# A change to a kernel

A Trainium2 kernel in raw Bass. Each change is traced through the code before it is run; then its result is given, and at the end why.

## The inputs

From the reference program:

~~~python
D_MODEL = 1024
BATCH = 1
SEQ = 256
DEPTH = 2
ATTN_HEADS = 8
ATTN_HEAD_DIM = 64
ATTN_WIDTH = ATTN_HEADS * ATTN_HEAD_DIM
IDX_HEADS = 4
IDX_HEAD_DIM = 64
MAX_TOPK = 256
Q_BLOCK = 128
HGRN_HEADS = 4
HGRN_KEY_DIM = 128
HGRN_VAL_DIM = 128
HGRN_F_WIDTH = HGRN_HEADS * HGRN_KEY_DIM
HGRN_WIDTH = HGRN_HEADS * HGRN_VAL_DIM
HGRN_CHUNK = 64
D_FF = -(-8 * D_MODEL // (3 * 256)) * 256
ROPE_THETA = 10000.0
EPS = 1e-6
IN_WIDTHS = (ATTN_WIDTH, ATTN_WIDTH, ATTN_WIDTH,
             IDX_HEADS * IDX_HEAD_DIM, IDX_HEAD_DIM, IDX_HEADS,
             HGRN_F_WIDTH, HGRN_F_WIDTH, HGRN_WIDTH, HGRN_WIDTH,
             D_MODEL, D_MODEL)
D_IN = sum(IN_WIDTHS)
DEPTH_2 = 1
D_MIX = D_MODEL
ATTN_WIDTH_2 = D_MIX // 2
HEAD_DIM = 64
N_HEADS = ATTN_WIDTH_2 // HEAD_DIM
CONV_WIDTH = D_MIX - ATTN_WIDTH_2
CONV_GROUPS = CONV_WIDTH // HEAD_DIM
CONV_K = 31
D_IN_2 = 3 * ATTN_WIDTH_2 + N_HEADS + 2 * CONV_WIDTH
D_FF_2 = int(math.ceil((8 * D_MODEL / 3) / 256) * 256)
def setup_inputs(seed=0):
    out = dict(first_inputs(seed))
    for name, value in second_inputs(seed + 1).items():
        if name != "x":
            out[name + "_2"] = value
    return out
def setup_inputs(seed=0):
    import zlib
    import numpy as np
    out = dict(_drawn_inputs(seed))
    spreads = {}
    factors = {'norm_mix': 4.07,
     'norm_ffn': 4.4,
     'q_norm': 8.0,
     'k_norm': 8.0,
     'hgrn_norm': 8.0,
     'hgrn_lower_bound': 6.234,
     'conv_b_2': 64.0,
     'conv_ln_g_2': 37.312,
     'conv_ln_b_2': 200.0,
     'mix_pre_g_2': 13.019,
     'mix_post_g_2': 34.224,
     'ffn_pre_g_2': 27.312,
     'ffn_post_g_2': 36.6,
     'ada_b_2': 4.0}
    for name, (base, spread) in spreads.items():
        noise = np.random.default_rng([zlib.crc32(name.encode()), seed]).standard_normal(out[name].shape)
        drawn = base * np.exp(spread * noise) if base else spread * noise
        out[name] = __import__('jax').numpy.asarray(drawn.astype(out[name].dtype))
    for name, factor in factors.items():
        out[name] = (out[name] * factor).astype(out[name].dtype)
    return out
~~~

## The kernel

This version passes the check below. Parts that the changes do not touch are left out, as marked.

~~~python
import math
from contextlib import ExitStack
import numpy as np
import concourse.bass as bass
from concourse import mybir
F32 = mybir.dt.float32
F32R = mybir.dt.float32r
I32 = mybir.dt.int32
U8 = mybir.dt.uint8
ALU = mybir.AluOpType
ACT = mybir.ActivationFunctionType
AX = mybir.AxisListType.X
P = 128
D = 1024
T = 256
NT = T // P
KC = D // P
DH = 64
H = 8
IH = 4
TOPK = 64
RH = 4
CH = 64
FF = 2816
FS = FF // 256
CONV_K = 31
SCALE = DH ** -0.5
EPS = 1e-6
NEG = -1e30
TAKEN = -3e38
LEVELS = (1, 2, 4, 8, 16, 32, 64)
LEVEL_UNITS = (1, 1, 0, 1, 0, 1, 0, 0)
RAW = 6
SPL = 3
UC = 256
COLS = {}
# ... lines 37 to 40 left out
NPAR = sum(n for _, n in COLS.values())
CCOLS = {"ident": (0, 128), "vis": (128, 256), "inv": (384, 32), "eps": (416, 1)}
NCON = 417
W_AQ, W_AK, W_AV, W_IQ, W_IK, W_HQ, W_HF, W_HI, W_HG, W_GA, W_GB = (
    0, 512, 1024, 1536, 1792, 1860, 2372, 2884, 3396, 3908, 4932)
IKW = DH + IH
V_Q, V_K, V_V, V_F, V_VAL, V_GATE = 0, 512, 1024, 1536, 1544, 2056
PADW = T + CONV_K - 1
def ffn_units(b):
    out = []
    for i in range(FS):
        out += [("gate", b, i, UC * i, UC), ("up", b, i, FF + UC * i, UC)]
        if i:
            out.append(("down", b, i - 1, 0, 0))
    out.append(("down", b, FS - 1, 0, 0))
    return out
# ... lines 57 to 60 left out
        for name, w, kind, n in (("aq", W_AQ, "tw", 2), ("ak", W_AK, "tw", 2), ("av", W_AV, "tw", 2),
                                 ("hf", W_HF, "fm", 2), ("hq", W_HQ, "fm", 2), ("hg", W_HG, "fm", 2),
                                 ("ga", W_GA, "fm", 2), ("hi", W_HI, "tw", 2)):
# ... lines 64 to 69 left out
    for name, w, kind in (("gate0", V_GATE, "fm"), ("val0", V_VAL, "fm"), ("f", V_F, "fm"),
                          ("q0", V_Q, "fm"), ("q1", V_Q + UC, "fm"), ("k0", V_K, "fm"), ("k1", V_K + UC, "fm"),
                          ("v0", V_V, "tm"), ("v1", V_V + UC, "tm"),
                          ("gate1", V_GATE + UC, "fm"), ("val1", V_VAL + UC, "fm")):
# ... lines 74 to 77 left out
UNITS = plan_units()
U0 = {b: min(n for n, u in enumerate(UNITS) if u[1] == b) for b in range(3)}
UOUT = {b: min(n for n, u in enumerate(UNITS) if u[:2] == ("out", b)) for b in range(3)}
UFF = {b: min(n for n, u in enumerate(UNITS) if u[:2] == ("gate", b)) for b in range(3)}
ADA_LAYER = 12
ADA_STEP = (1, 2, 3, 4, 5, 5, 6, 7, 8, 9, 9, 10)
ADA_AFTER = {UFF[b] + n: ADA_LAYER * b + j for b in range(2)
             for j, n in enumerate((3, 6, 11, 14, 17, 20, 23, 24, 26, 29, 32, 35))}
def dmas_of(m):
    return 2 if UNITS[m][0] == "merge" else 1
LANDED = []
for _m in range(len(UNITS)):
    LANDED.append((LANDED[_m - RAW] if _m >= RAW else 0) + 16 * dmas_of(_m))
def scaled_after(u):
    return u[1] < 2 and (u[2] in ("ix0", "ix1", "aq0", "aq1", "ak0", "ak1") or u[0] in ("gate", "up") and u[2] < 2)
def shifted(u):
    return u[1] == 2 and (u[2] in ("gate0", "val0") or u[0] in ("gate", "up") and u[2] == 0)
def first_half(u):
    return u[0] == "tw" and u[2][-1] == "0"
def evac_engine(u):
    kind, b, name = u[:3]
    if kind == "up":
        return "gu"
    if kind == "merge" or (kind == "out" and b < 2) or (kind == "gate" and scaled_after(u)) or name in ("val0", "val1", "f") or shifted(u):
        return "dve"
    return None if kind == "down" or first_half(u) else "act"
def plan_banks():
    count, bank, last, out = {"act": 0, "dve": 0, "gu": 0}, 0, {}, []
    for u in UNITS:
        e = evac_engine(u)
        banks, free = [], []
        if e:
            count[e] += 1
        if u[0] == "tw" and e:
            banks = out[-1][0]
            for x in banks:
                last[x] = (e, count[e])
        elif e or first_half(u):
            for _ in range(2 if u[0] in ("merge", "tw") or shifted(u) else 1):
                banks.append(bank)
                if bank in last:
                    free.append(last[bank])
                bank = (bank + 1) % 4
            for x in banks if e else []:
                last[x] = (e, count[e])
        out.append((banks, free, count[e] if e else 0))
    return out
BANKS = plan_banks()
def build(nc, a, out):
    base = (nc.sbuf_base + 31) // 32 * 32
    def at(name, shape, dt, off_kb):
        return nc.alloc_sbuf_tensor_at(name, shape, dt, offset=base + int(off_kb * 1024))[:]
    raw = [at(f"raw{i}", [P, 2048], F32, 8 * i) for i in range(RAW)]
    wh = [at(f"w_hi{i}", [P, 2048], F32R, 48 + 8 * i) for i in range(SPL)]
    wl = [at(f"w_lo{i}", [P, 2048], F32R, 72 + 8 * i) for i in range(SPL)]
    xT = at("xT", [P, KC, T], F32, 96)
    hh = at("h_hi", [P, KC, T], F32R, 104)
    hl = at("h_lo", [P, KC, T], F32R, 112)
    hn = at("h_norm", [P, KC, T], F32, 120)
    rel = at("rel", [P, IH, T], F32, 120)
    ytm = at("y_tm", [P, NT, 512], F32, 120)
    scr = at("scratch", [P, RH, T], F32, 124)
    rs = at("rstd", [P, T], F32, 198)
    xg_h = at("x_gained_hi", [P, KC, T], F32R, 167)
    xg_l = at("x_gained_lo", [P, KC, T], F32R, 175)
    xs_h = at("x_shifted_hi", [P, KC, T + 2], F32R, 166.5)
    xs_l = at("x_shifted_lo", [P, KC, T + 2], F32R, 174.75)
    q_tm = at("q_tm", [P, NT, 512], F32, 128)
# ... lines 146 to 169 left out
    AT = at("AT", [P, RH, 3, P], F32, 167)
# ... lines 171 to 185 left out
    sg = [at(f"silu_g{i}", [P, 512], F32, 183 + 2 * i) for i in range(2)]
    gu = at("gu", [P, 512], F32, 187)
# ... lines 188 to 200 left out
    def small(name, shape, dt=F32):
        t = nc.alloc_sbuf_tensor_at(name, shape, dt, offset=top[0])[:]
        top[0] += (int(np.prod(shape[1:])) * (1 if dt == U8 else 4) + 31) // 32 * 32
        return t
# ... lines 205 to 230 left out
    def pc(name, i=0, n=1):
        o = COLS[name][0] + i
        return par[:, o:o + n]
    S = [nc.alloc_psum_tensor(f"stream{i}", [P, 512], F32)[:] for i in range(4)]
    A = [nc.alloc_psum_tensor(f"steps{i}", [P, 512], F32)[:] for i in range(4)]
    sem = nc.alloc_semaphore
    class Event:
        def __init__(self, name, n=1):
            self.sem, self.n, self.seen = sem(name), n, 0
        def at(self, b, i=0):
            return self.sem, b * self.n + i + 1
        def upto(self, b):
            return self.sem, (b + 1) * self.n
    class Lane:
        def __init__(self, name):
            self.sem, self.count, self.last = sem(name), 0, None
        def step(self):
            self.count += 1
            self.last = (self.sem, self.count)
            return self.sem, 1
        def mark(self, event):
            event.seen += 1
            self.last = (event.sem, event.seen)
            return event.sem, 1
# ... lines 255 to 257 left out
    def lo_at(m):
        return split_lo, m + 1
    ada_summed, ada_done = sem("ada_summed"), sem("ada_done")
    evac = {"act": sem("evac_by_act"), "dve": sem("evac_by_dve")}
    x_in = [sem(f"x_in{j}") for j in range(4)]
    gains_in, par_in, out_done = sem("gains_in"), sem("params_in"), sem("out_done")
    ones_set, cact_set = Event("ones_set"), Event("cact_set")
    rope_arg, rope_trig, lb_exp, lb_set, lb_max = (Event(n) for n in ("rope_arg", "rope_trig", "lb_exp", "lb_set", "lb_max"))
    n_sq, n_ms, n_rs, n_hn, n_hi, n_lo = (Event(n, k) for n, k in (
        ("norm_squares", 4), ("norm_sum", 1), ("norm_rstd", 1), ("norm_out", 4), ("norm_hi", 4), ("norm_lo", 4)))
    n_fold, p_fold = Event("norm_squares_folded", 4), Event("post_squares_folded", 4)
    p_sq, p_ms, p_rs = Event("post_squares", 4), Event("post_sum"), Event("post_rstd")
    x_hi, x_lo, n_rt, rt_set = Event("x_gained_hi", 4), Event("x_gained_lo", 4), Event("rstd_turned"), Event("rstd_of_token_set")
    sg_silu, d_part = Event("gate_silu_set", 2), Event("down_part", 3)
    x_new = Event("x_updated", 4)
    y_copied = Event("y2_copied", 4)
    x2_new = Event("x2_updated", 4)
    ada_out = Event("ada_evacuated")
    ada_unit = (U0[1] + 4, U0[2] + 2)
    ada_bank = [BANKS[m][0][0] for m in ada_unit]
    gains_set = Event("gains_set")
    sh_hi, sh_lo, v_sig, g_silu = (Event(n) for n in ("shift_hi", "shift_lo", "value_gate_set", "shifted_silu_set"))
    i_rot, i_t, iT_set = Event("index_rotated", 2), Event("index_transposed", 2), Event("index_T_set", 2)
    s_mm, s_relu, s_used, s_sel = (Event(n, k) for n, k in (
# ... lines 282 to 295 left out
    f_gu, f_hi, f_lo = Event("gu_set", FS), Event("gu_hi_set", FS), Event("gu_lo_set", FS)
    evac["gu"] = f_gu.sem
# ... lines 298 to 304 left out
    def name_of(m):
        return UNITS[m][2]
    def unit(b, name):
        return next(m for m, u in enumerate(UNITS) if u[1] == b and u[2] == name and u[0] in ("tm", "tw", "fm"))
    def ncols(m):
        return {"down": UC, "merge": UC}.get(UNITS[m][0], UNITS[m][4])
    def held(m):
        return 2048 if UNITS[m][0] in ("down", "merge") else (4 if UNITS[m][0] == "tw" else KC) * ncols(m)
    def bank(m, i=0):
        return S[BANKS[m][0][i]]
    def evacuated(m):
        return evac[evac_engine(UNITS[m])], BANKS[m][2]
    HEAD_ORDER = (0, 2, 1, 3, 4, 6, 5, 7)
    conv_bank = bank(UOUT[2] + 3)
    def logit_bank(B, h):
        c = (h // 2) % 2
        return B[h % 2 + 2 * (h // 4)][:, T * c:T * c + T]
    def pair_bank(i, g):
        return A[2 * ((i + 1) % 2) + g].rearrange("p (c t q) -> p c t q", c=2, t=NT)
    def pair_free(b, i, g):
        if i < 0:
            return r_diag.at(b, g)
        return r_free.at(b, 2 * i + g) if i < 5 else r_copy.at(b, 2 * (i - 5) + g)
    def heads(ap, n):
        return ap.rearrange("p t (h d) -> p t h d", h=n)
    def block_cols(w, b, c, n):
        return w[b].rearrange("(k p) n -> p k n", p=P)[:, :, c:c + n]
    def load_ada(sp, i):
        b, j = i // ADA_LAYER, i % ADA_LAYER
        if j == 0:
            sp.wait_ge(unit_done, UOUT[b])
            sp.wait_ge(*g_lo.at(b, 3))
        if i >= 2:
            sp.wait_ge(ada_summed, i - 1)
        sp.dma_start(ada_raw[i % 2].rearrange("p (k n) -> p k n", n=UC), block_cols(a["ada_w_2"], 0, UC * i, UC))\
            .then_inc(ada_landed[i % 2], 16)
# ... lines 341 to 344 left out
        kind, b, name, c, w = UNITS[m]
# ... lines 346 to 380 left out
    def _(pe):
        cur = [0]
        def three(dst, w_h, w_l, x_h, x_l, start, stop):
            pe.matmul(dst, w_h, x_h, start=start, stop=False, skip_group_check=True)
            pe.matmul(dst, w_h, x_l, start=False, stop=False, skip_group_check=True)
            return pe.matmul(dst, w_l, x_h, start=False, stop=stop, skip_group_check=True)
        def merge_half(m, half):
            hi = wh[m % SPL].rearrange("p (k n) -> p k n", k=KC)
            lo = wl[m % SPL].rearrange("p (k n) -> p k n", k=KC)
            x_h, x_l = (yh_h, yh_l) if half else (ya_h, ya_l)
            for n in range(2):
                for k in range(4):
                    ws = (slice(None), 4 * half + k, slice(P * n, P * n + P))
                    mm = three(bank(m, half)[:, T * n:T * n + T], hi[ws], lo[ws], x_h[:, k, :], x_l[:, k, :], k == 0, k == 3)
            return mm
        def first_merges(b):
            m = cur[0]
            cur[0] += 2
            pe.wait_ge(*a_lo.upto(b))
            for i in range(2):
                pe.wait_ge(*lo_at(m + i))
                for e, c in BANKS[m + i][1]:
                    pe.wait_ge(evac[e], c)
                merge_half(m + i, 0)
            pe.wait_ge(*r_lo.at(b))
            for i in range(2):
                merge_half(m + i, 1).then_inc(unit_done, 1)
        def stream(count, before=None, between=None):
            for _ in range(count):
# ... lines 410 to 419 left out
                for e, c in BANKS[m][1]:
                    pe.wait_ge(evac[e], c)
                if m in ada_unit:
                    pe.wait_ge(*ada_out.at(0, b - 1))
                wait = dict(before or {})
                by_pair = bool(wait)
                before = None
                h_h, h_l = (xg_h, xg_l) if scaled_after(UNITS[m]) else (xs_h, xs_l) if shifted(UNITS[m]) else (hh, hl)
                def in_order(n_out, n_in):
                    order = [(n, k) for n in range(n_out) for k in range(n_in)]
                    return sorted(order, key=lambda x: x[1] // 2) if by_pair else order
                def ready(k):
                    for x in wait.pop(k, ()):
                        pe.wait_ge(*x)
# ... lines 434 to 445 left out
                        ts = slice(P * t, P * t + P)
                        ready(k0 + k)
                        dst = bank(m, t)[:, 0:w]
                        pe.matmul(dst, h_h[:, k0 + k, ts], hi[:, k, :], start=k0 + k == 0, stop=False)
                        pe.matmul(dst, h_l[:, k0 + k, ts], hi[:, k, :], start=False, stop=False)
                        mm = pe.matmul(dst, h_h[:, k0 + k, ts], lo[:, k, :], start=False, stop=k0 + k == KC - 1)
                elif kind == "merge":
                    for half in range(2):
                        mm = merge_half(m, half)
                elif kind == "down":
                    ready(0)
                    g_h, g_l = gu_h[name % 2], gu_l[name % 2]
                    pe.wait_ge(*f_lo.at(b, name))
                    for n in range(KC):
                        for k in range(2):
                            ws = (slice(None), k, slice(P * n, P * n + P))
                            mm = three(A[n // 2][:, T * (n % 2):T * (n % 2) + T], hi[ws], lo[ws], g_h[:, k, :],
                                       g_l[:, k, :], name == 0 and k == 0 and n % 2 == 0,
                                       name == FS - 1 and k == 1)
# ... lines 465 to 480 left out
        def modulation(b):
            for e, c in BANKS[ada_unit[b]][1]:
                pe.wait_ge(evac[e], c)
            pe.wait_ge(ada_summed, ADA_LAYER * (b + 1))
            for j in range(2 * ADA_LAYER):
                mm = pe.matmul(S[ada_bank[b]][:, j:j + 1], ada_sum[:, j // 2, P * (j % 2):P * (j % 2) + P], ones[:, 0:1],
                               start=True, stop=True)
            mm.then_inc(ada_done, 1)
        def norm_sum(ni):
            for j in range(4):
                pe.wait_ge(*n_fold.at(ni, j))
                mm = pe.matmul(A[0][:, 0:T], ones, hn[:, 2 * j, :], start=j == 0, stop=j == 3)
            mm.then_inc(n_ms.sem, 1)
        def square_sum(ni, j):
            pe.wait_ge(*n_sq.at(ni, j))
            for k in (2 * j, 2 * j + 1):
                mm = pe.matmul(A[0][:, 0:T], ones, hn[:, k, :], start=k == 0, stop=k == KC - 1)
            if j == 3:
                mm.then_inc(n_ms.sem, 1)
        def post_sum(i):
            if i:
                pe.wait_ge(*y_copied.at(0, 0))
            for j in range(4):
                pe.wait_ge(*p_fold.at(i, j))
                mm = pe.matmul(A[0][:, 0:T], ones, hn[:, 2 * j, :], start=j == 0, stop=j == 3)
            mm.then_inc(p_ms.sem, 1)
        def normed(ni, pairs=range(4)):
            return {2 * j: [n_lo.at(ni, j)] for j in pairs}
        def gained(ni, pairs=range(4)):
            return {2 * j: [x_lo.at(ni, j)] for j in pairs}
        def transposes(dst_banks, src, ev, chunks):
            for c in range(chunks):
                for t in range(NT):
                    mm = pe.transpose(dst_banks[c // 2][:, T * (c % 2) + P * t:T * (c % 2) + P * t + P],
                                      src[:, t, P * c:P * c + P], ident)
                if c % 2 == 1 or chunks == 1:
                    mm.then_inc(ev.sem, 1)
        def attend(b, qt, free):
            n_s = P * (qt + 1)
            qs = slice(P * qt, P * qt + P)
            B = A
# ... lines 522 to 560 left out
        def last_chunk():
            for e, c in BANKS[UOUT[2] + 3][1]:
                pe.wait_ge(evac[e], c)
            pe.wait_ge(*evacuated(unit(2, "val1")))
            for j in range(CONV_K):
                if j % 8 == 0:
                    pe.wait_ge(*c_diag.at(0, j // 8))
                mm = pe.matmul(conv_bank[:, 0:T], diag[j], upad[:, 3, j:j + T], start=j == 0, stop=j == CONV_K - 1)
            mm.then_inc(c_tap.sem, 1)
        def out_block(m, k, n, x_h, x_l, kk):
            ws = (slice(None), k, slice(P * n, P * n + P))
            hi = wh[m % SPL].rearrange("p (k n) -> p k n", k=KC)
            lo = wl[m % SPL].rearrange("p (k n) -> p k n", k=KC)
            return three(bank(m)[:, T * n:T * n + T], hi[ws], lo[ws], x_h[:, kk, :], x_l[:, kk, :], k == 0 and n == 0,
                         k == KC - 1)
# ... lines 576 to 593 left out
        def feed_forward(b):
            if b == 2:
                pe.wait_ge(*sh_lo.at(1))
                stream(1, gained(5), between=lambda j: square_sum(5, j))
                stream(1)
                stream(3 * FS - 2, normed(5))
                return
            stream(1, gained(2 * b + 1))
            norm_sum(2 * b + 1)
            stream(1)
            pe.wait_ge(*n_rs.at(2 * b + 1))
            stream(3)
            stream(3 * FS - 5, normed(2 * b + 1))
# ... lines 607 to 750 left out
    def _(act):
        lane = Lane("act_lane")
# ... lines 753 to 758 left out
        def f(out_, in_, func, **kw):
            return act.activation(out_, in_, func, **kw)
        def split(m):
            if m >= len(UNITS):
                return
            act.wait_ge(landed[m % RAW], LANDED[m])
            if m >= SPL:
                act.wait_ge(unit_done, m - SPL + 1)
            n = held(m)
            f(wh[m % SPL][:, 0:n], raw[m % RAW][:, 0:n], ACT.Copy).then_inc(split_hi, 1)
        def step():
            cur[0] += 1
        def split_ahead():
            split(cur[0] - 1 + SPL)
        def tick(n=1):
            for _ in range(n):
                step()
                split_ahead()
        def here():
            return cur[0] - 1
        def emptied():
            lane.last = (evac["act"], BANKS[here()][2])
            return evac["act"], 1
        def unit_in(m=None):
            act.wait_ge(unit_done, (here() if m is None else m) + 1)
        def b2(m):
            return bank(m).rearrange("p (c t) -> p c t", c=2)
        def rstd(dst, src, n, ev_in, ev_out, load=True):
            if load:
                act.preload_act_table_set("natural_log_exp_and_others")
            act.wait_ge(*ev_in)
            f(dst, src, ACT.Ln, scale=1.0 / n, bias=eps[0:dst.shape[0], :]).then_inc(*lane.step())
            act.wait_ge(*lane.last)
            f(dst, dst, ACT.Exp, scale=-0.5).then_inc(*lane.mark(ev_out))
        def shift_hi(i):
            f(xs_h[:, :, T:T + 2], mod[:, 3 * i, :].unsqueeze(2).broadcast_to([P, KC, 2]), ACT.Copy).then_inc(*lane.mark(sh_hi))
        def shifted_in(dst, m, func, event):
            act.wait_ge(*evacuated(m))
            for c in range(2):
                ins = f(dst[:, c, :], dst[:, c, :], func, bias=sbias[:, 0, c:c + 1])
                ins.then_inc(*(lane.mark(event) if c else lane.step()))
        def gained_hi(ni, g, j):
            dst = xg_h if ni < 4 else xs_h[:, :, 0:T]
            for k in (2 * j, 2 * j + 1):
                ins = f(dst[:, k, :], xT[:, k, :], ACT.Copy, scale=g(k))
                ins.then_inc(*(lane.mark(x_hi) if k % 2 else lane.step()))
        def square(ni, j):
            f(hn[:, 2 * j:2 * j + 2, :], xT[:, 2 * j:2 * j + 2, :], ACT.Square).then_inc(*lane.mark(n_sq))
        def normed_hi(ni):
            for j in range(4):
                act.wait_ge(*n_hn.at(ni, j))
                if ni < 4:
                    f(hh[:, 2 * j:2 * j + 2, :], hn[:, 2 * j:2 * j + 2, :], ACT.Copy).then_inc(*lane.mark(n_hi))
                else:
                    for k in (2 * j, 2 * j + 1):
                        ins = f(hh[:, k, :], hn[:, k, :], ACT.Identity, bias=mod[:, 3 * (ni - 4), k:k + 1])
                        ins.then_inc(*(lane.mark(n_hi) if k % 2 else lane.step()))
        def post(i, src):
            for j in range(4):
                ins, ready, ev = src(j)
                if j == 3:
                    act.preload_act_table_set("natural_log_exp_and_others")
                act.wait_ge(*ready)
                f(hn[:, 2 * j:2 * j + 2, :], ins, ACT.Square).then_inc(*lane.mark(p_sq))
                f(y2[:, 2 * j:2 * j + 2, :], ins, ACT.Copy).then_inc(*(ev or lane.mark(y_copied)))
                if ev:
                    lane.last = (ev[0], BANKS[UOUT[2] + j][2])
# ... lines 826 to 828 left out
        def attend(b, qt):
            n_s = P * (qt + 1)
            B = A
# ... lines 832 to 841 left out
            for i in range(n_b):
                act.wait_ge(*a_pt.at(b, (0, 2)[qt] + i))
                if qt == 0:
                    dst = prT[:, 4 * i:4 * i + 4, 0, :]
                else:
                    dst = prT[:, 2 * i:2 * i + 2, :, :].rearrange("p h s q -> p (h s) q")
                f(dst, B[i].rearrange("p (n q) -> p n q", n=4), ACT.Copy).then_inc(*lane.mark(a_pte))
            yield
            act.wait_ge(*a_yt.at(b, qt))
            src = (B[3] if qt == 0 else B[1]).rearrange("p (c q) -> p c q", c=4)
            f(ya_h[:, :, P * qt:P * qt + P], src, ACT.Copy).then_inc(*lane.mark(a_hi))
            yield
        def feed_forward(b):
            if b == 2:
                rstd(rs, A[0][:, 0:T], D, n_ms.at(5), n_rs, load=False)
                normed_hi(5)
            for i in range(FS):
                tick()
                if shifted(UNITS[here()]):
                    shifted_in(sg[i].rearrange("p (c t) -> p c t", c=2), here(), ACT.Silu, g_silu)
                elif scaled_after(UNITS[here()]):
                    if i == 0:
                        rstd(rs, A[0][:, 0:T], D, n_ms.at(2 * b + 1), n_rs)
                    act.wait_ge(*evacuated(here()))
                    f(sg[i % 2], sg[i % 2], ACT.Silu).then_inc(*lane.mark(sg_silu))
                    if i == 0:
                        normed_hi(2 * b + 1)
                else:
                    unit_in()
                    if i >= 2:
                        act.wait_ge(*f_gu.at(b, i - 2))
                    f(sg[i % 2], bank(here()), ACT.Silu).then_inc(*emptied())
                tick()
                act.wait_ge(*f_gu.at(b, i))
                if i >= 2:
                    act.wait_ge(unit_done, UFF[b] + 3 * (i - 2) + 5)
                f(gu_h[i % 2].rearrange("p c t -> p (c t)"), gu, ACT.Copy).then_inc(f_hi.sem, 1)
                lane.last = f_hi.at(b, i)
                if i:
                    tick()
            step()
        def wide_evac(dst, c=0):
            for t in range(NT):
                how = dict(scale=rs_t[:, t:t + 1]) if scaled_after(UNITS[here()]) else {}
                ins = f(dst[:, t, :], bank(here(), t)[:, c:c + dst.shape[2]], ACT.Copy, **how)
                ins.then_inc(*(emptied() if t == NT - 1 else lane.step()))
        def mixer(b, x_ready):
            gain_of = lambda k: pc("norm_mix", 8 * b + k)
# ... lines 890 to 912 left out
            act.wait_ge(*n_rt.at(b))
            f(rs_t, A[3][:, 0:2 * P].rearrange("p (t n) -> p n t", t=NT)[:, 0, :], ACT.Copy).then_inc(*lane.mark(rt_set))
            act.wait_ge(*lane.last)
            for t in range(NT):
                f(iq[:, t, :], bank(here(), t)[:, 0:UC], ACT.Copy, scale=rs_t[:, t:t + 1]).then_inc(*lane.step())
            wide_evac(ikw[:, :, 0:IKW], UC)
            split_ahead()
            if b == 0:
                f(cact, pc("c", 0, 8), ACT.Silu).then_inc(*lane.mark(cact_set))
            for j in range(2):
                tick()
# ... lines 924 to 926 left out
                else:
                    for i, (dst, src) in enumerate(((iqT.rearrange("p c t -> p (c t)"), A[1]), (ikT, A[2][:, 0:T]))):
                        act.wait_ge(*i_t.at(b, i))
                        f(dst, src, ACT.Copy).then_inc(*lane.mark(iT_set))
                    normed_hi(2 * b)
                    if b == 0:
# ... lines 933 to 958 left out
            for i in range(2):
                act.wait_ge(*qk_t.at(b, i))
                f(qT[:, 2 * i:2 * i + 2, :].rearrange("p c t -> p (c t)"), A[2 + i], ACT.Copy).then_inc(*lane.mark(qkT_set))
            qk_rstd(b, 1)
            tick(2)
            unit_in()
            wide_evac(v)
            for j in range(2):
# ... lines 967 to 973 left out
                f(scr[:, 2 * j:2 * j + 2, :], b2(here()), ACT.Sigmoid).then_inc(*lane.step())
                f(hk[:, 2 * j:2 * j + 2, :], b2(here()), ACT.Sigmoid, scale=-1.0).then_inc(*emptied())
            first, second = attend(b, 0), attend(b, 1)
            next(first)
            tick()
            unit_in()
            f(hq[:, 0:2, :], b2(here()), ACT.Silu).then_inc(*emptied())
            next(first)
            tick()
            unit_in()
            f(hq[:, 2:4, :], b2(here()), ACT.Silu).then_inc(*emptied())
            tick()
            unit_in()
# ... lines 987 to 992 left out
            def evac_copy(dst):
                tick()
                unit_in()
                f(dst, b2(here()), ACT.Copy).then_inc(*emptied())
# ... lines 997 to 1048 left out
        def qk_rstd(b, i):
            rstd(qss[:, i, :], qss[:, i, :], DH, qk_ss.at(b, i), qk_rs, load=b == 0 and i == 0)
# ... lines 1051 to 1063 left out
        def value_gate():
            tick()
            unit_in()
            f(sgate, b2(here()), ACT.Sigmoid).then_inc(*emptied())
        def diagonals(n):
            for j in range(8 * n, min(8 * n + 8, CONV_K)):
                o = COLS["conv_w"][0] + CONV_K * 3 + j
                ins = f(diag[j], ident, ACT.Copy, scale=par[:, o:o + 1])
                ins.then_inc(*(lane.mark(c_diag) if j in (7, 15, 23, CONV_K - 1) else lane.step()))
# ... lines 1073 to 1085 left out
        act.wait_ge(ada_done, 2)
        f(qa[DH:DH + H], ident[DH:DH + H, DH:DH + H].unsqueeze(2).broadcast_to([H, H, T]), ACT.Copy).then_inc(*lane.step())
        for i, dst in enumerate((qa, ka)):
            for j in range(2):
                tick()
                unit_in()
                for n in range(2):
                    ins = f(dst[0:DH, 4 * j + n:4 * j + 4:2, :], b2(here())[DH * n:DH * n + DH], ACT.Copy)
                    ins.then_inc(*(emptied() if n else lane.step()))
                if i and j:
                    act.wait_ge(*n_lo.upto(4))
# ... lines 1097 to 1103 left out
        for j in range(2):
            tick()
            unit_in()
            f(v[:, :, UC * j:UC * j + UC], b2(here()), ACT.Copy).then_inc(*emptied())
            if j == 0:
                next(first)
        act.wait_ge(*evacuated(unit(2, "val0")))
        value_gate()
        next(first)
# ... lines 1113 to 1117 left out
        act.wait_ge(*c_ms.at(0))
        f(rs, conv_bank[:, T:2 * T], ACT.Copy, scale=1.0 / 512).then_inc(*lane.mark(c_mu))
        next(second)
        act.wait_ge(*c_cen.at(0))
# ... lines 1122 to 1124 left out
        for c in range(4):
            act.wait_ge(*c_aff.at(0, c))
            f(cv[:, c, :], cv[:, c, :], ACT.Silu, bias=pc("ln_b", c)).then_inc(*lane.mark(c_act))
            act.wait_ge(*lane.last)
            f(yc_h[:, c, :], cv[:, c, :], ACT.Copy).then_inc(*lane.mark(c_hi))
        post(0, lambda j: (b2(UOUT[2] + j), (unit_done, UOUT[2] + j + 1), (evac["act"], 1)))
        act.wait_ge(*gains_set.at(1))
# ... lines 1132 to 1141 left out
    def _(dve):
        lane = Lane("dve_lane")
        cur = [0]
        tt, ts_, stt = dve.tensor_tensor, dve.tensor_scalar, dve.scalar_tensor_tensor
        def split(m):
            if m >= len(UNITS):
                return
            dve.wait_ge(split_hi, m + 1)
            if m >= SPL:
                dve.wait_ge(unit_done, m - SPL + 1)
            n = held(m)
            tt(wl[m % SPL][:, 0:n], raw[m % RAW][:, 0:n], wh[m % SPL][:, 0:n].bitcast(F32), ALU.subtract)\
                .then_inc(split_lo, 1)
            lane.last = lo_at(m)
        def step():
            cur[0] += 1
        def split_ahead():
            split(cur[0] - 1 + SPL)
        def tick(n=1):
            for _ in range(n):
                step()
                split_ahead()
        def here():
            return cur[0] - 1
        def unit_in(m=None):
            dve.wait_ge(unit_done, (here() if m is None else m) + 1)
        def emptied():
            lane.last = (evac["dve"], BANKS[here()][2])
            return evac["dve"], 1
        def fold(j, squares, done):
            dve.wait_ge(*squares)
            tt(hn[:, 2 * j, :], hn[:, 2 * j, :], hn[:, 2 * j + 1, :], ALU.add).then_inc(*lane.mark(done))
        def shift_lo(i):
            dve.wait_ge(*sh_hi.at(i))
            tt(xs_l[:, :, T:T + 2], mod[:, 3 * i, :].unsqueeze(2).broadcast_to([P, KC, 2]),
               xs_h[:, :, T:T + 2].bitcast(F32), ALU.subtract).then_inc(*lane.mark(sh_lo))
        def shifted_evac(dst, i, done):
            unit_in()
            for c in range(2):
                tt(dst[:, c, :], bank(here(), c)[:, 0:T], rs, ALU.mult).then_inc(*lane.step())
            for c in range(2):
                ins = dve.tensor_copy(sbias[:, i, c:c + 1], bank(here(), c)[:, T:T + 1])
                ins.then_inc(*(emptied() if c and done else lane.step()))
        def gained_lo(ni, g, j):
            hi, lo = (xg_h, xg_l) if ni < 4 else (xs_h[:, :, 0:T], xs_l[:, :, 0:T])
            dve.wait_ge(*x_hi.at(ni, j))
            for k in (2 * j, 2 * j + 1):
                ins = stt(lo[:, k, :], xT[:, k, :], g(k), hi[:, k, :].bitcast(F32), ALU.mult, ALU.subtract)
                ins.then_inc(*(lane.mark(x_lo) if k % 2 else lane.step()))
        def squares_folded(ni, pairs=range(4)):
            for j in pairs:
                fold(j, n_sq.at(ni, j), n_fold)
        def scaled_evac(dst):
            unit_in()
            tt(dst, bank(here()).rearrange("p (c t) -> p c t", c=2), rs.unsqueeze(1).broadcast_to([P, 2, T]), ALU.mult)\
                .then_inc(*emptied())
        def normalise(ni, g, shift=None):
            def low(j):
                dve.wait_ge(*n_hi.at(ni, j))
                if shift:
                    for k in (2 * j, 2 * j + 1):
                        ins = stt(hl[:, k, :], hn[:, k, :], shift(k), hh[:, k, :].bitcast(F32), ALU.add, ALU.subtract)
                        ins.then_inc(*(lane.mark(n_lo) if k % 2 else lane.step()))
                    return
                tt(hl[:, 2 * j:2 * j + 2, :], hn[:, 2 * j:2 * j + 2, :], hh[:, 2 * j:2 * j + 2, :].bitcast(F32),
                   ALU.subtract).then_inc(*lane.mark(n_lo))
            dve.wait_ge(*n_rs.at(ni))
            for k in range(KC):
                ins = stt(hn[:, k, :], xT[:, k, :], g(k), rs, ALU.mult, ALU.mult)
                ins.then_inc(*(lane.mark(n_hn) if k % 2 else lane.step()))
                if k % 2 and k > 1:
                    low(k // 2 - 1)
            low(3)
        def modulation(b):
            n = 2 * ADA_LAYER
            dve.wait_ge(ada_done, b + 1)
            flat = mod.rearrange("p j c -> p (j c)")[:, n * b:n * b + n]
            tt(flat, S[ada_bank[b]][:, 0:n], pc("ada_b", n * b, n), ALU.add).then_inc(*lane.mark(ada_out))
        def rotate(x, n, cos, sin):
            xs, rt = heads(x, n), heads(rot[:, :, 0:n * DH], n)
            c = cos.unsqueeze(2).broadcast_to([P, NT, n, DH])
            s = sin.unsqueeze(2).broadcast_to([P, NT, n, DH])
            tt(rt[:, :, :, 0:32], xs[:, :, :, 32:64], s[:, :, :, 0:32], ALU.mult).then_inc(*lane.step())
            tt(rt[:, :, :, 32:64], xs[:, :, :, 0:32], s[:, :, :, 32:64], ALU.mult).then_inc(*lane.step())
            dve.wait_ge(*lane.last)
            tt(xs, xs, c, ALU.mult).then_inc(*lane.step())
            dve.wait_ge(*lane.last)
            return xs, rt
        def qk(b, i, x):
            dve.wait_ge(*qk_sq.at(b, i))
            dve.tensor_reduce(qss[:, i, :], qsq.rearrange("p t (h d) -> p (t h) d", h=H), AX, ALU.add).then_inc(*lane.mark(qk_ss))
            xs, rt = rotate(x, H, tcos[:, i], tsin[:, i])
            tt(x, x, rot, ALU.add).then_inc(*lane.step())
            dve.wait_ge(*qk_rs.at(b, i))
            dve.wait_ge(*lane.last)
            x3 = x.rearrange("p t (h d) -> p (t h) d", h=H)
            tt(x3, x3, qss[:, i, :].unsqueeze(2).broadcast_to([P, NT * H, DH]), ALU.mult).then_inc(*lane.mark(qk_rot))
        def select(b, qt):
# ... lines 1240 to 1243 left out
            for h in range(IH):
                w = iwh[:, qt, h:h + 1]
                if h == 0:
                    ts_(sc, rel[:, h, 0:n_s], w, None, ALU.mult).then_inc(*lane.step())
                else:
                    dve.wait_ge(*lane.last)
# ... lines 1250 to 1262 left out
            dve.wait_ge(*lane.last)
            ts_(sel[:, qt, 0:n_s], sc, TAKEN, None, ALU.is_equal).then_inc(*lane.step())
            dve.wait_ge(*lane.last)
            stt(sel[:, qt, 0:n_s], sel[:, qt, 0:n_s], -NEG, seen, ALU.mult, ALU.add).then_inc(*lane.mark(s_sel))
            yield
        def attend(b, qt, bias):
            n_s = P * (qt + 1)
            B = A
# ... lines 1271 to 1279 left out
            dve.wait_ge(*lane.last)
            ts_(mx[:, qt, :], mx[:, qt, :], -SCALE, None, ALU.mult).then_inc(*lane.mark(a_mx))
            yield
            dve.wait_ge(*a_ex.at(b, qt))
# ... lines 1284 to 1295 left out
        def halves(ap, h):
            v_ = ap.rearrange("p c (n two h) -> p c n two h", two=2, h=h)
            return v_[:, :, :, 0, :], v_[:, :, :, 1, :]
        def longer_blocks(i):
            first, second = halves(blk[i], 1)
            tt(blk[i + 1].unsqueeze(3), first, second, ALU.mult).then_inc(*lane.step())
        def longer_decay(b, i, g):
            h = 2 ** i
            gs = slice(2 * g, 2 * g + 2)
            first, second = halves(blk[i][:, gs, :], 1)
            q2 = halves(qp[:, gs, :], h)[1]
            k1 = halves(hk[:, gs, :], h)[0]
            shape = [P, 2, T // (2 * h), h]
            dve.wait_ge(*r_lv.at(b, 2 + 2 * i + g))
            tt(q2, q2, first.broadcast_to(shape), ALU.mult).then_inc(*lane.step())
            tt(k1, k1, second.broadcast_to(shape), ALU.mult).then_inc(*lane.mark(r_m))
        def take(b, i, g):
            dve.wait_ge(*r_lv.at(b, 2 + 2 * i + g))
            dve.wait_ge(*pair_free(b, i - 1, g))
            mask = msk[:, i, :].unsqueeze(1).unsqueeze(1).broadcast_to([P, 2, NT, P])
            dve.copy_predicated(AT[:, 2 * g:2 * g + 2, 0:3:2, :], mask, pair_bank(i, g)).then_inc(*lane.mark(r_free))
        def sum_ada(i):
            dve.wait_ge(ada_landed[i % 2], 16 * (i // 2 + 1))
            w = ada_raw[i % 2].rearrange("p (k n) -> p k n", n=UC)
            acc = ada_sum[:, i % ADA_LAYER, :]
            ts_(acc, w[:, 0, :], cact[:, 0:1], None, ALU.mult).then_inc(*lane.step())
            for k in range(1, KC):
                dve.wait_ge(*lane.last)
                ins = stt(acc, w[:, k, :], cact[:, k:k + 1], acc, ALU.mult, ALU.add)
                ins.then_inc(*(lane.step() if k < KC - 1 else (ada_summed, 1)))
        def feed_forward(b):
            if b < 2:
                dve.wait_ge(*cact_set.at(0))
            if b == 1:
                dve.wait_ge(ada_done, 1)
            if b == 2:
                normalise(5, lambda k: gain[:, 1, k:k + 1], lambda k: mod[:, 3, k:k + 1])
            for i in range(FS):
                tick()
                late = scaled_after(UNITS[here()])
                shift = shifted(UNITS[here()])
                if shift:
                    dve.wait_ge(*n_rs.at(5))
                    shifted_evac(sg[i].rearrange("p (c t) -> p c t", c=2), 0, True)
                if late:
                    if i == 0:
                        dve.wait_ge(*n_rs.at(2 * b + 1))
                    scaled_evac(sg[i % 2].rearrange("p (c t) -> p c t", c=2))
                    if i == 0:
                        normalise(2 * b + 1, lambda k: pc("norm_ffn", 8 * b + k))
                tick()
                if late:
                    dve.wait_ge(*sg_silu.at(b, i))
                    s3 = sg[i % 2].rearrange("p (c t) -> p c t", c=2)
                    tt(s3, s3, rs.unsqueeze(1).broadcast_to([P, 2, T]), ALU.mult).then_inc(*lane.step())
                    dve.wait_ge(*lane.last)
                elif not shift:
                    dve.wait_ge(evac["act"], BANKS[here() - 1][2])
                unit_in()
                if i:
                    dve.wait_ge(*f_hi.at(b, i - 1))
                    dve.wait_ge(*f_lo.at(b, i - 1))
                if shift:
                    g3 = gu.rearrange("p (c t) -> p c t", c=2)
                    shifted_evac(g3, 1, False)
                    dve.wait_ge(*lane.last)
                    dve.wait_ge(*g_silu.at(0))
                    for c in range(2):
                        ins = stt(g3[:, c, :], g3[:, c, :], sbias[:, 1, c:c + 1], sg[i][:, T * c:T * c + T], ALU.add, ALU.mult)
                        ins.then_inc(*(lane.mark(f_gu) if c else lane.step()))
                else:
                    tt(gu, bank(here()), sg[i % 2], ALU.mult).then_inc(*lane.mark(f_gu))
                dve.wait_ge(*f_hi.at(b, i))
                if i >= 2:
                    dve.wait_ge(unit_done, UFF[b] + 3 * (i - 2) + 5)
                tt(gu_l[i % 2].rearrange("p c t -> p (c t)"), gu,
                          gu_h[i % 2].rearrange("p c t -> p (c t)").bitcast(F32), ALU.subtract).then_inc(*lane.mark(f_lo))
                for j in range(ADA_LAYER if b < 2 else 0):
                    if ADA_STEP[j] == i:
                        sum_ada(ADA_LAYER * b + j)
                if i:
                    tick()
            step()
        def mixer(b):
# ... lines 1380 to 1395 left out
            step()
            dve.wait_ge(*evacuated(unit(b, "ix1")))
            dve.wait_ge(*lane.last)
            xs, rt = rotate(iq, IH, cosT, sinT)
            tt(xs, xs, rt, ALU.add).then_inc(*lane.mark(i_rot))
            ts_(iwh, ikw[:, :, DH:IKW], IH ** -0.5, None, ALU.mult).then_inc(*lane.step())
            dve.wait_ge(*lane.last)
            xs, rt = rotate(ikw[:, :, 0:DH], 1, cosT, sinT)
# ... lines 1404 to 1411 left out
            else:
                modulation(0)
                dve.wait_ge(*lane.last)
                ts_(gain[:, 0, :], mod[:, 1, :], 1.0, None, ALU.add).then_inc(*lane.step())
                dve.wait_ge(*lane.last)
                tt(gain[:, 0, :], gain[:, 0, :], pc("mix_pre", 0, 8), ALU.mult).then_inc(*lane.mark(gains_set))
# ... lines 1418 to 1433 left out
            tick(2)
            dve.wait_ge(*evacuated(unit(b, "hf1")))
            if b == 0:
                dve.wait_ge(*lb_set.at(0))
# ... lines 1438 to 1452 left out
            tick()
            dve.wait_ge(*evacuated(unit(b, "hq1")))
            for g in range(2):
                gs = slice(2 * g, 2 * g + 2)
# ... lines 1457 to 1526 left out
        def post(i, g):
            dve.wait_ge(*p_rs.at(i))
            for c in range(KC):
                if c % 2 == 0 and c:
                    dve.wait_ge(*lane.last)
                stt(ytmp[:, c % 2, :], y2[:, c, :], g(c), rs, ALU.mult, ALU.mult).then_inc(*lane.step())
                if c % 2:
                    dve.wait_ge(*lane.last)
                    x = xT[:, c - 1:c + 1, :]
                    tt(x, x, ytmp, ALU.add).then_inc(*lane.mark(x2_new))
                    if i == 0 and c > 1:
                        gained_lo(5, lambda k: gain[:, 1, k:k + 1], c // 2 - 1)
# ... lines 1539 to 1589 left out
        def setup_tables():
            dve.wait_ge(*rope_trig.at(0))
            dve.tensor_copy(cosT[:, :, 32:64], cosT[:, :, 0:32]).then_inc(*lane.step())
            ts_(sinT[:, :, 0:32], sinT[:, :, 32:64], -1.0, None, ALU.mult).then_inc(*lane.step())
            dve.wait_ge(*lane.last)
# ... lines 1595 to 1612 left out
        def conv(taps, chunks):
            for j in taps:
                for c in chunks:
                    o = COLS["conv_w"][0] + CONV_K * c + j
                    w, src = par[:, o:o + 1], upad[:, c, j:j + T]
                    if j == 0:
                        ts_(cv[:, c, :], src, w, pc("conv_b", c), ALU.mult, ALU.add).then_inc(*lane.step())
                    else:
                        dve.wait_ge(lane.sem, lane.count + 1 - len(chunks))
                        ins = stt(cv[:, c, :], src, w, cv[:, c, :], ALU.mult, ALU.add)
                        ins.then_inc(*(lane.mark(c_conv) if j == CONV_K - 1 and c == 2 else lane.step()))
# ... lines 1624 to 1694 left out
def _params(i):
    def cols(x):
        return np.ascontiguousarray(x).reshape(-1, P).T
    conv = np.concatenate([np.ascontiguousarray(i["conv_w_2"][0]).T.reshape(4, P, CONV_K)[c] for c in range(4)], axis=1)
    b_f = np.zeros((P, 1), np.float32)
    b_f[0:H, 0] = i["b_f_2"][0]
    parts = [cols(i[n]) for n in ("norm_mix", "norm_ffn", "hgrn_norm", "hgrn_lower_bound", "mix_pre_g_2",
                                  "mix_post_g_2", "ffn_pre_g_2", "ffn_post_g_2", "ada_b_2", "conv_b_2",
                                  "conv_ln_g_2", "conv_ln_b_2", "c_2")]
    return np.ascontiguousarray(np.concatenate(parts + [conv, b_f], axis=1))
# ... lines 1705 to 1717 left out
_WEIGHTS = ["w_in", "w_proj_attn", "w_proj_hgrn", "w_out", "w_ffn_in", "w_ffn_out", "w_in_2", "w_o_2",
            "w_ffn_in_2", "w_ffn_out_2", "ada_w_2"]
def kernel(**inputs):
# ... lines 1721 to 1736 left out
    aps = {k: nc.dram_tensor("in_" + k, x.shape, mybir.dt.from_np(x.dtype), kind="ExternalInput").ap()
           for k, x in arrays.items()}
    out = nc.dram_tensor("out", (D, T), F32, kind="ExternalOutput").ap()
# ... lines 1740 to 1743 left out
~~~

## The check

Each version is built for the chip and then run in the instruction-level simulator with its race detector on. The run must end, and the outputs must be finite and agree with the reference within bounds. A version can fail by a data race, a semaphore race, a deadlock, NaN or inf, wrong values, a read of memory that it has not written, or a refusal by the build. The simulator fills memory that was never written with NaN and refuses most reads of bytes that still belong to an earlier tile.

## Change 1, to the kernel above

~~~diff
--- before.py
+++ after.py
@@ -92,13 +92,15 @@
     return u[1] < 2 and (u[2] in ("ix0", "ix1", "aq0", "aq1", "ak0", "ak1") or u[0] in ("gate", "up") and u[2] < 2)
 def shifted(u):
     return u[1] == 2 and (u[2] in ("gate0", "val0") or u[0] in ("gate", "up") and u[2] == 0)
+def both_parts(u):
+    return u[0] in ("gate", "up") and not scaled_after(u) and not shifted(u)
 def first_half(u):
     return u[0] == "tw" and u[2][-1] == "0"
 def evac_engine(u):
     kind, b, name = u[:3]
     if kind == "up":
         return "gu"
-    if kind == "merge" or (kind == "out" and b < 2) or (kind == "gate" and scaled_after(u)) or name in ("val0", "val1", "f") or shifted(u):
+    if kind == "merge" or (kind == "out" and b < 2) or (kind == "gate" and (scaled_after(u) or both_parts(u))) or name in ("val0", "val1", "f") or shifted(u):
         return "dve"
     return None if kind == "down" or first_half(u) else "act"
 def plan_banks():
@@ -113,7 +115,7 @@
             for x in banks:
                 last[x] = (e, count[e])
         elif e or first_half(u):
-            for _ in range(2 if u[0] in ("merge", "tw") or shifted(u) else 1):
+            for _ in range(2 if u[0] in ("merge", "tw") or shifted(u) or both_parts(u) else 1):
                 banks.append(bank)
                 if bank in last:
                     free.append(last[bank])
@@ -123,6 +125,7 @@
         out.append((banks, free, count[e] if e else 0))
     return out
 BANKS = plan_banks()
+BOTH_GATES = [u[1:3] for u in UNITS if u[0] == "gate" and both_parts(u)]
 def build(nc, a, out):
     base = (nc.sbuf_base + 31) // 32 * 32
     def at(name, shape, dt, off_kb):
@@ -133,6 +136,7 @@
     xT = at("xT", [P, KC, T], F32, 96)
     hh = at("h_hi", [P, KC, T], F32R, 104)
     hl = at("h_lo", [P, KC, T], F32R, 112)
+    h_both = at("h_hi_and_lo", [P, 2, KC, T], F32R, 104)
     hn = at("h_norm", [P, KC, T], F32, 120)
     rel = at("rel", [P, IH, T], F32, 120)
     ytm = at("y_tm", [P, NT, 512], F32, 120)
@@ -269,6 +273,7 @@
     p_sq, p_ms, p_rs = Event("post_squares", 4), Event("post_sum"), Event("post_rstd")
     x_hi, x_lo, n_rt, rt_set = Event("x_gained_hi", 4), Event("x_gained_lo", 4), Event("rstd_turned"), Event("rstd_of_token_set")
     sg_silu, d_part = Event("gate_silu_set", 2), Event("down_part", 3)
+    both_silu = sem("both_gate_silu_set")
     x_new = Event("x_updated", 4)
     y_copied = Event("y2_copied", 4)
     x2_new = Event("x2_updated", 4)
@@ -452,6 +457,14 @@
                 elif kind == "merge":
                     for half in range(2):
                         mm = merge_half(m, half)
+                elif both_parts(UNITS[m]):
+                    for n, k in in_order(2, KC):
+                        ready(k)
+                        ws = (slice(None), k, slice(P * n, P * n + P))
+                        pe.matmul(bank(m, n).rearrange("p (i t) -> p i t", i=2), hi[ws], h_both[:, :, k, :], start=k == 0,
+                                  stop=False, skip_group_check=True)
+                        mm = pe.matmul(bank(m, n)[:, 0:T], lo[ws], hh[:, k, :], start=False, stop=k == KC - 1,
+                                       skip_group_check=True)
                 elif kind == "down":
                     ready(0)
                     g_h, g_l = gu_h[name % 2], gu_l[name % 2]
@@ -867,10 +880,8 @@
                     if i == 0:
                         normed_hi(2 * b + 1)
                 else:
-                    unit_in()
-                    if i >= 2:
-                        act.wait_ge(*f_gu.at(b, i - 2))
-                    f(sg[i % 2], bank(here()), ACT.Silu).then_inc(*emptied())
+                    act.wait_ge(*evacuated(here()))
+                    f(sg[i % 2], sg[i % 2], ACT.Silu).then_inc(both_silu, 1)
                 tick()
                 act.wait_ge(*f_gu.at(b, i))
                 if i >= 2:
@@ -1195,6 +1206,15 @@
             unit_in()
             tt(dst, bank(here()).rearrange("p (c t) -> p c t", c=2), rs.unsqueeze(1).broadcast_to([P, 2, T]), ALU.mult)\
                 .then_inc(*emptied())
+        def add_parts(dst):
+            unit_in()
+            for n in range(2):
+                parts = bank(here(), n)
+                ins = dve.tensor_reduce(dst[:, T * n:T * n + T], parts.rearrange("p (i t) -> p t i", i=2), AX, ALU.add)
+                if n == 0 or UNITS[here()][0] == "up":
+                    ins.then_inc(*lane.step())
+                else:
+                    ins.then_inc(*emptied())
         def normalise(ni, g, shift=None):
             def low(j):
                 dve.wait_ge(*n_hi.at(ni, j))
@@ -1331,9 +1351,13 @@
             if b == 2:
                 normalise(5, lambda k: gain[:, 1, k:k + 1], lambda k: mod[:, 3, k:k + 1])
             for i in range(FS):
-                tick()
+                step()
                 late = scaled_after(UNITS[here()])
                 shift = shifted(UNITS[here()])
+                both = both_parts(UNITS[here()])
+                if both:
+                    add_parts(sg[i % 2])
+                split_ahead()
                 if shift:
                     dve.wait_ge(*n_rs.at(5))
                     shifted_evac(sg[i].rearrange("p (c t) -> p c t", c=2), 0, True)
@@ -1349,8 +1373,6 @@
                     s3 = sg[i % 2].rearrange("p (c t) -> p c t", c=2)
                     tt(s3, s3, rs.unsqueeze(1).broadcast_to([P, 2, T]), ALU.mult).then_inc(*lane.step())
                     dve.wait_ge(*lane.last)
-                elif not shift:
-                    dve.wait_ge(evac["act"], BANKS[here() - 1][2])
                 unit_in()
                 if i:
                     dve.wait_ge(*f_hi.at(b, i - 1))
@@ -1363,6 +1385,11 @@
                     for c in range(2):
                         ins = stt(g3[:, c, :], g3[:, c, :], sbias[:, 1, c:c + 1], sg[i][:, T * c:T * c + T], ALU.add, ALU.mult)
                         ins.then_inc(*(lane.mark(f_gu) if c else lane.step()))
+                elif both:
+                    add_parts(gu)
+                    dve.wait_ge(*lane.last)
+                    dve.wait_ge(both_silu, BOTH_GATES.index((b, i)) + 1)
+                    tt(gu, gu, sg[i % 2], ALU.mult).then_inc(*lane.mark(f_gu))
                 else:
                     tt(gu, bank(here()), sg[i % 2], ALU.mult).then_inc(*lane.mark(f_gu))
                 dve.wait_ge(*f_hi.at(b, i))
~~~

### Trace

1. Hunks, in order.
- `both_parts(u)`: gate and up units neither `scaled_after` nor `shifted`.
- `evac_engine`: these gates move from "act" to "dve".
- `plan_banks`: these gates and ups take two stream banks.
- `BOTH_GATES`: list of (b, i).
- `h_both`: [P,2,KC,T] F32R at 104 KiB, over `hh` and `hl`.
- `both_silu`: one new semaphore.
- PE branch: two matmuls per (n, k) into `bank(m, n)`.
- ACT: waits for `evacuated(here())`, then silu in place on `sg[i % 2]`.
- DVE `add_parts`: two `tensor_reduce` from PSUM.
- DVE `feed_forward`: `tick` becomes `step`, `add_parts`, `split_ahead`; the evac-by-act wait goes; a new branch builds `gu`.

2. Which units change? For b<2, `u[2] < 2` is scaled, so i=2..10 take the new path: 9 gates each. For b=2 only i=0 is shifted, so i=1..10: 10 gates. `BOTH_GATES` holds 28 entries; (0,2) has index 0, (1,2) index 9, (2,1) index 18, (2,10) index 27. ACT increments `both_silu` once per such gate in the same order, so DVE waits for 1, 10, 19 and 28 match. One incrementer and one waiter leave no ambiguity.

3. Does `h_both` name the right bytes? `hh` is 8*256*4 = 8192 bytes at 104 KiB, and `hl` starts at 112 KiB. `h_both[:, 0, k, :]` is `hh[:, k, :]` and `h_both[:, 1, k, :]` is `hl[:, k, :]`. The bytes are written under the names `hh` (ACT, F32R) and `hl` (DVE, F32R) before the first read. Nothing is written under `h_both` itself; a memory-based simulator sees written bytes, and both writers produce F32R. Whether a builder check goes by name is not printed.

4. Matmul legality: the moving operand is [P,2,256], 512 columns, and the output is 512 fp32, 2048 bytes. The Trainium skill's PSUM page limits one matmul output to one bank, so this fits exactly. The stationary slice is 128 columns. Dim 0 is the partition; the step of 2048 elements between the halves stays inside the tensor row.

5. Accumulation bits. For n=0, k=0 the wide matmul has `start=True` on the whole bank; the next one, `lo` by `hh`, has `start=False` on columns 0:256 and adds. At k=1 the wide matmul adds on all 512. For n=1 the same happens in the other bank, so no start clears another group's bits. With pair order the sequence is (0,0),(0,1),(1,0),(1,1),(0,2)...; each bank still sees k=0 first. At the end columns 0:256 hold hi*hh + lo*hh and 256:512 hold hi*hl: the three products of `three`. The last wide matmul has `stop=False`; the skill gives `last_mm` no hardware effect, both calls skip the group check, and the following matmul in the bank stops.

6. Are input waits kept? In b<2 the streams are 1+1+3 units: gate0, up0, gate1, up1, down0. The next stream begins at gate2 with `normed`. For b=2 it begins at gate1 with `normed(5)`. `ready(0)` precedes k=0 and waits for `n_lo` pair 0; `hl` is produced after `hh` of the pair, so both halves are ready. Keys 2, 4, 6 are met before k=2, 4, 6.

7. Bank plan. Take gate 5 with banks x, x+1; up 5 gets x+2, x+3; down 4 uses `A`; gate 6 gets x, x+1, freed by ("dve", count of gate 5). Up 6 waits for ("gu", count of up 5), which is `f_gu` of i=5. Gate 2 in b<2 takes two banks from single-bank predecessors; the loop appends one free entry per bank. An odd start gives banks 3 and 0, which `bank(m, n)` handles by list. Both reduces read before the DVE increment: n=0 steps the lane, n=1 is `emptied()`. DVE is strict FIFO, and the DVE count rises once per gate as planned.

8. Do other users of stream banks break? `ada_unit` takes `BANKS[m][0][0]`, recomputed. For b=2, `U0[2] + 2` follows gate0 and val0, two banks each, so its bank's last user is gate0 as before. `conv_bank` is also in block 2 before its feed-forward, where the rotation is as before. For `U0[1] + 4` the unit order is partly left out; the free list is still derived from the plan. Block 1's position of `modulation` on PE is not printed.

9. `sg[i % 2]` reuse. ACT's removed `f_gu.at(b, i - 2)` wait protected DVE's read of `sg`. Now DVE writes `sg` first, at gate i. At i=4, DVE's read of `sg[0]` at i=2 was followed by `dve.wait_ge(*f_hi.at(b, 2))`, which ACT posts only after `f_gu.at(b, 2)`. So the read has completed. ACT's silu at i=2 finished before that read through `both_silu` (or `sg_silu` for i<2 in b<2, and `g_silu` for i=0 in b=2). For b=2, i=1, `sg[1]` may overlay hidden buffers; `xs_l` ends at 174.75 + 8.06 = 182.81 KiB, below 183. The write waits for gate1's `unit_done`, which needs `n_lo` and therefore the `n_hi` of ACT and everything earlier on both engines. Ordered as far as printed lines show.

10. ACT side: `evacuated(here())` gives (evac dve, BANKS[m][2]), posted after the second reduce, so both halves of `sg` are present. ACT's `lane.last` is not set by the silu; it becomes `f_hi.at(b, i)` before any later use shown.

11. `gu` path: at i=5 DVE waits for `f_hi` and `f_lo` of i=4, then `add_parts(gu)` waits for the unit. `UNITS[here()][0] == "up"`, so both reduces use `lane.step()`. `dve.wait_ge(*lane.last)` covers the second and, by FIFO, the first. Then `both_silu`, then the product marks `f_gu`. `f_gu` also frees the up banks after the reads. The deleted evac-by-act wait is replaced by `both_silu`.

12. Reduce shape: "p (i t) -> p t i" is [P,256,2] with the inner step 256; X reduces i, output [P,256] at T*n. That matches the former layout of [n*T+t]. Input PSUM, output SBUF, fp32: one PSUM tensor input, legal for VectorE.

13. Could it deadlock? At gate m DVE now waits for `unit_done` m+1 before `split(m + 3)`, which already demanded `unit_done` m+1. PE's gate m needs `split_lo` m, issued three units earlier. ACT's tick at m posts `split_hi` for m+3 before waiting for DVE's evacuation, and DVE evacuates before waiting for that split. At up, DVE's split of m+4 needs ACT's up tick, which follows the silu, which needs only the evacuation already done. PE's up needs `f_gu` of i-1. No cycle.

14. Weighing: no fault follows from the printed lines. The riskiest new access is DVE's write of `sg[i % 2]`, closed by DVE's wait `f_hi.at(b, i)` two steps earlier; next comes the read through the alias `h_both`, closed by `normed` waits on `n_lo`. The forecast is a pass, with leftover doubt about the alias name and hidden bank users.

Verdict before the run: it passes the check (chance of passing: 84 in 100).

### Result

The version read memory that it had not written, or went out of bounds.

~~~text
RuntimeError: Attempt to read data for sbuf tensor h_hi_and_lo_64 (id: 21) accessed memory that's potentially conflicting with
  - h_hi_62 (line 132, 
~~~

## Trying a fix

The refused read is of `h_hi_and_lo`, whose bytes conflict with `h_hi`; the rest of the message is cut. Line 132 is the shared allocation inside `at`, not a line of arithmetic. The change allocates `h_both` at 104 KiB for 16 KiB, over `hh` (104 to 112) and `hl` (112 to 120). `normed_hi` writes through `hh`, and `low` through `hl`; no printed line writes through `h_both`. The wide matmul then reads `h_both[:, :, k, :]`, so its bytes belong to another allocation however well `n_lo` orders it. Step 3 had the addresses right but assumed that only written bytes count. The line `h_both = at(...)` set this off. A repair must give writers and reader one allocation; making `hh` and `hl` views of `h_both` also covers `hl` and leaves every address unchanged.

~~~diff
--- before.py
+++ after.py
@@ -135,7 +135,7 @@
     wl = [at(f"w_lo{i}", [P, 2048], F32R, 72 + 8 * i) for i in range(SPL)]
     xT = at("xT", [P, KC, T], F32, 96)
-    hh = at("h_hi", [P, KC, T], F32R, 104)
-    hl = at("h_lo", [P, KC, T], F32R, 112)
     h_both = at("h_hi_and_lo", [P, 2, KC, T], F32R, 104)
+    hh = h_both[:, 0, :, :]
+    hl = h_both[:, 1, :, :]
     hn = at("h_norm", [P, KC, T], F32, 120)
     rel = at("rel", [P, IH, T], F32, 120)
~~~

Every write through `hh` or `hl` now belongs to the tensor that the wide matmul reads, at the same bytes and with the same [P, KC, T] shapes, so the refusal goes. No space or count changes. The risk left is in left-out lines that use `hh` or `hl`, and in a fault hidden behind the first: a check that takes the two-part read as one span, or the bank rotation around `modulation`. The waits traced hold, so a pass is likely. Chance of passing: 83 in 100.

The patched version passed the check.

The run confirms that giving the writers and the wide read one allocation is enough for the check, and that the check finds no second fault behind it; the patched version was not run on a chip. The patch only quiets the check: addresses, data, instructions and waits are those of the failing version. It adds no order and gives up no part of the change. The bank rotation that the forecast doubted needed no edit.

## Why change 1 failed

The deciding rule is that bytes belong to the allocation through which they were last written, whatever their address. It comes from the stated check, which refuses a read of bytes that still belong to an earlier tile. Before the change, PE read these bytes through `hh` and `hl`, the names that ACT and DVE wrote. By the code's arithmetic a chip would read the intended halves after the `n_lo` waits, so this fault is the checker's only.

The trace in hindsight. Step 3 held the place and passed over it. It noted "Nothing is written under `h_both` itself", then assumed "a memory-based simulator sees written bytes" and left the name question to an unprinted builder check. The stated check, set beside three `at(...)` calls at 104, 112 and 104 KiB, was enough to forecast the refusal. Step 14 is therefore wrong that "no fault follows from the printed lines". It ranked the alias second, kept a doubt about its name, and closed it with the `n_lo` waits, which order the accesses but do not change which allocation owns the bytes.

To carry over. When a change adds a second named allocation over bytes that existing tensors fill, check that the bytes it reads were last written through that same allocation or a view of it; correct addresses and semaphore waits do not satisfy a checker that tracks ownership by allocation.
